# A change to a kernel

A Trainium2 kernel in raw Bass. Each change is traced through the code before it is run; then its result is given, and at the end why.

## The inputs

From the reference program:

~~~python
D_MODEL = 1024
BATCH = 1
SEQ = 1024
DEPTH = 1
HEAD_DIM = 64
N_SB_HEADS = 8
N_FOX_HEADS = 8
D_SB = N_SB_HEADS * HEAD_DIM
D_FOX = N_FOX_HEADS * HEAD_DIM
D_MIX = D_SB + D_FOX
D_IN = 3 * D_SB + 3 * D_FOX + D_MIX + N_FOX_HEADS
Q_BLOCK = 128
EPS = 1e-6
kernel_name = "hybrid_stickbreaking_fox_adaln"
_drawn_inputs = setup_inputs
def setup_inputs(seed: int = 0) -> dict:
    key = jax.random.key(seed)
    ks = jax.random.split(key, 12)
    x = jax.random.normal(ks[0], (BATCH, SEQ, D_MODEL), jnp.float32)
    c = jax.random.normal(ks[1], (BATCH, D_MODEL), jnp.float32)
    w_ada = jax.random.normal(ks[2], (DEPTH, D_MODEL, 3 * D_MODEL), jnp.float32) * (0.1 * D_MODEL ** -0.5)
    b_ada = jax.random.normal(ks[3], (DEPTH, 3 * D_MODEL), jnp.float32) * 0.02
    g_norm = 1.0 + 0.02 * jax.random.normal(ks[4], (DEPTH, D_MODEL), jnp.float32)
    w_in = jax.random.normal(ks[5], (DEPTH, D_MODEL, D_IN), jnp.float32) * (D_MODEL ** -0.5)
    b_f = (jnp.linspace(1.0, 6.0, N_FOX_HEADS, dtype=jnp.float32)[None, :]
           + 0.1 * jax.random.normal(ks[6], (DEPTH, N_FOX_HEADS), jnp.float32))
    g_grp = 1.0 + 0.02 * jax.random.normal(ks[7], (DEPTH, D_MIX), jnp.float32)
    w_out = jax.random.normal(ks[8], (DEPTH, D_MIX, D_MODEL), jnp.float32) * (D_MIX ** -0.5)
    g_final = 1.0 + 0.02 * jax.random.normal(ks[9], (D_MODEL,), jnp.float32)
    return {"x": x, "c": c, "w_ada": w_ada, "b_ada": b_ada, "g_norm": g_norm,
            "w_in": w_in, "b_f": b_f, "g_grp": g_grp, "w_out": w_out, "g_final": g_final}
def setup_inputs(seed=0):
    import zlib
    import numpy as np
    out = dict(_drawn_inputs(seed))
    spreads = {}
    factors = {'g_norm': 3.303, 'g_grp': 5.587, 'g_final': 2.848}
    for name, (base, spread) in spreads.items():
        noise = np.random.default_rng([zlib.crc32(name.encode()), seed]).standard_normal(out[name].shape)
        drawn = base * np.exp(spread * noise) if base else spread * noise
        out[name] = __import__('jax').numpy.asarray(drawn.astype(out[name].dtype))
    for name, factor in factors.items():
        out[name] = (out[name] * factor).astype(out[name].dtype)
    return out
~~~

## The kernel

This version passes the check below. Parts that the changes do not touch are left out, as marked.

~~~python
from contextlib import ExitStack
import numpy as np
import concourse.bass as bass
from concourse import mybir
def hybrid_trunk_kernel(nc, x, x_t, c, w_ada_t, const_cols, w_blocks, w_f, w_out, g_final, identity, out):
    fp32 = mybir.dt.float32
    fp32r = mybir.dt.float32r
    bf16 = mybir.dt.bfloat16
    ALU = mybir.AluOpType
    ACT = mybir.ActivationFunctionType
    P = 128
    SEQ, D = x.shape
    HD = 64
    DC = D // P
    TB = SEQ // P
    HALF = 512
    NHALF = SEQ // HALF
# ... lines 18 to 24 left out
    SCALE = HD ** -0.5
# ... lines 26 to 38 left out
    blocks = [(0, "q"), (0, "k"), (0, "v"), (-1, "f")]
    for p in range(PAIRS):
        if p + 1 < PAIRS:
            blocks += [(p + 1, "q"), (p + 1, "k"), (p, "g"), (p + 1, "v")]
        else:
# ... lines 44 to 50 stand in the diff
    k_units = [i for i, u in enumerate(units) if u[1] == "k"]
    def w_block(p, kind):
        t, j = p % 2, p // 2
        group = 6 + t if kind == "g" else 3 * t + "qkv".index(kind)
        return w_blocks[group * (N_TYPE // P) + j]
    first_pieces = [(0, 0), (0, 1), (0, 2)]
    for d in range(3, DC):
        first_pieces += [(1, d - 3), (0, d)]
    first_pieces += [(1, d) for d in range(DC - 3, DC)]
# ... lines 60 to 86 left out
    LO_UNITS = numbered([u for u in units if u[1] != "v"])
    LAST = PAIRS - 1
    Y_SPLIT = numbered([LAST - 1, LAST])
    jobs = [("w", h, m) for h in range(NHALF) for m in range(DC)]
    jobs += [("y", h, m) for m in range(LAST - 2) for h in range(NHALF)]
# ... lines 92 to 111 left out
    with ctx:
        def sb(name, shape, dt=fp32):
            return ctx.enter_context(nc.sbuf_tensor(name, shape, dt))
# ... lines 115 to 118 left out
        w_split_dram = nc.dram_tensor("w_split_scratch", (NHALF, 2, P, DC, HALF), fp32, kind="Internal").ap()
# ... lines 120 to 122 left out
        h_hi = sb("h_hi", [P, DC, SEQ], fp32r)
        w_raw = sb("w_raw", [P, DC, P])
        w_f_raw = sb("w_f_raw", [P, DC, 8])
        w_hi = sb("w_hi", [P, 2, DC, P], fp32r)
        w_lo = sb("w_lo", [P, 2, DC, P], fp32r)
        def sb_with_early(name, shape, early_shapes):
            base = (nc.sbuf_base + 31) // 32 * 32
            whole = sb(name, shape, fp32r)
# ... lines 131 to 140 left out
        h_lo, (_, x_rows) = sb_with_early("h_lo", [P, DC, SEQ], [[P, DC // 2, SEQ], [P, DC // 2, SEQ]])
# ... lines 142 to 145 left out
        work = sb("work", [P, 9, SEQ])
        U = [work[:, 0, :], work[:, 1, :]]
        R = [work[:, 2, :], work[:, 3, :]]
# ... lines 149 to 152 left out
        sq_sum = sb("sq_sum", [P, 2, SEQ])
        spare = sb("spare", [P, 2, HALF])
        gate_half = spare[:, 0, :]
        o_shift = spare[:, 1, :].rearrange("p (s n) -> p s n", s=2)
        ident = sb("ident", [P, P])
        ident_bf = sb("ident_bf", [P, P], bf16)
        mask_f = sb("mask_f", [P, 2, P])
# ... lines 160 to 166 stand in the diff
        g_grp_sb = small[:, 56:64]
# ... lines 168 to 173 stand in the diff
        rms_t = small[:, 128:144]
        ss_o = small[:, 144:160]
        b_f_sb = small[0:8, 64:65]
        row_max = small[:, 164:168]
        neg_max = small[:, 168:170]
        row_sum = small[:, 170:172]
        row_inv = small[:, 172:174]
        bf_neg = small[0:8, 174:175]
        ss_last = small[:, 175:176]
        psum = ctx.enter_context(nc.psum_tensor("psum", [P, 8, 512], fp32))
        PROJ = [psum[:, i, :] for i in range(8)]
        SCORE = [psum[:, 2, :], psum[:, 3, :], psum[:, 4, :]]
        TRANS = [psum[:, 5, :], psum[:, 6, :]]
        OUT = psum[:, 7, :]
# ... lines 188 to 202 left out
        s_ada = sem("s_ada")
        s_b1 = sem("s_b1")
        s_acol = sem("s_acol")
# ... lines 206 to 208 left out
        s_hhi = sem("s_hhi")
# ... lines 210 to 213 left out
        s_wraw = sem("s_wraw")
        s_wearly = [sem(f"s_wearly{i}") for i in range(3)]
        s_fzero = sem("s_fzero")
        s_whi = sem("s_whi")
        s_wlo = sem("s_wlo")
        s_proj = sem("s_proj")
# ... lines 220 to 269 left out
        s_finh = sem("s_finh")
        s_fin = sem("s_fin")
        s_fsq = sem("s_fsq")
        s_done = sem("s_done")
        s_xr = [sem(f"s_xr{i}") for i in range(TB)]
# ... lines 275 to 281 stand in the diff
            return x_late[:, d, :] if th else work[:, d // 2, (d % 2) * HALF:(d % 2 + 1) * HALF]
        def x_room(th, d):
            return x_late[:, d:d + 2, :] if th else work[:, d // 2, :].rearrange("p (a n) -> p a n", a=2)
        def raw_of(b):
            return (w_raw[:], w_early[:, 0], w_early[:, 1], w_f_raw[:])[b] if b < N_FIRST else w_raw[:]
        def w_parts(b):
            if b in (2, 3):
                flat = stacks[:, 1, :, :, :].rearrange("p h s (c n) -> p (h s) c n", n=P)
                return flat[:, 2 * (b - 2)], flat[:, 2 * (b - 2) + 1]
            return w_hi[:, b % 2], w_lo[:, b % 2]
# ... lines 292 to 304 left out
        w_flat = w_raw[:].rearrange("p c n -> p (c n)")
# ... lines 306 to 326 left out
        def _(sp):
            sp.dma_start(CUM[0], c[0:1, :].partition_broadcast(P)).then_inc(s_c, 16)
            def load_w(b):
                sp.wait_ge(s_wlo, 1 if b == N_FIRST else b)
                sp.dma_start(w_raw[:], w_block(*blocks[b])).then_inc(s_wraw, 16)
            def load_ada(n):
                if n == 6:
                    sp.wait_ge(s_cact, 1)
                before = ada_slot_before(n)
                if before is not None:
                    sp.wait_ge(s_ada, before + 1)
# ... lines 338 to 340 left out
            def load_x(th, j):
                sp.dma_start(x_room(th, 2 * j),
                             x_t[th, 2 * j:2 * j + 2].rearrange("c p n -> p c n")).then_inc(s_x[4 * th + j], 16)
            for j in range(4):
# ... lines 345 to 350 stand in the diff
                sp.dma_start(x_rows[:, t, :], x_tiles[4 + t]).then_inc(s_xrow[t], 16)
            for n in range(2, 6):
                load_ada(n)
            for j in range(4):
# ... lines 355 to 357 left out
            load_w(N_FIRST)
            for n in range(2 * DC, 2 * DC + LATE_SLOTS):
                load_ada(n)
            def store_gate():
                sp.wait_ge(s_gate, 1)
                sp.dma_start(gate_dram.rearrange("a (b p) -> p (a b)", p=P), a_cols,
                             allow_slow_non_contiguous=True).then_inc(s_gst, 16)
            def load_job(n):
                kind, half, m = jobs[n]
                cols = slice(half * HALF, (half + 1) * HALF)
                slot = n % 2
                if (n - 1) // DC != n // DC and kind == "w":
# ... lines 370 to 372 left out
                    sp.dma_start(gate_half, gate_dram[0:1, cols].partition_broadcast(P)).then_inc(s_grow, 16)
# ... lines 374 to 381 left out
                sp.dma_start(R[slot][:, 0:HALF], src[:, cols]).then_inc(s_jld[slot], 16)
# ... lines 383 to 420 left out
            for g in range(UNITS):
                p, i = g // STEPS, g % STEPS
                b = N_FIRST + 4 * p + i // 4 + 1
                if i % 4 == 0 and b < len(blocks):
# ... lines 425 to 479 left out
        def _(pool):
            nc.gpsimd.memset(mask_f[:], 0.0).then_inc(s_mask, 1)
            nc.gpsimd.memset(w_parts(N_FIRST - 1)[0].bitcast(fp32), 0.0).then_inc(s_fzero, 1)
            pool.wait_ge(s_mask, 1)
            nc.gpsimd.affine_select(out=mask_f[:, 0, :], in_=mask_f[:, 0, :], compare_op=ALU.is_gt, fill=MASKED,
                                    base=0, pattern=[[-1, P]], channel_multiplier=1).then_inc(s_mask, 1)
# ... lines 486 to 504 stand in the diff
                piece, hi = R[slot][:, 0:HALF], R[slot][:, HALF:2 * HALF]
                pool.wait_ge(s_jld[slot], 16 * (n // 2 + 1))
                if kind == "w":
                    pool.wait_ge(s_grow, 16 * (half + 1))
                    nc.gpsimd.tensor_tensor(piece, piece, gate_half, ALU.mult).then_inc(s_jsc, 1)
                    pool.wait_ge(s_jsc, n + 1)
                nc.gpsimd.tensor_scalar(hi.bitcast(fp32r), piece, 1.0, 1.0, ALU.mult, ALU.mult).then_inc(s_jhi, 1)
                pool.wait_ge(s_jhi, n + 1)
                nc.gpsimd.tensor_tensor(piece.bitcast(fp32r), piece, hi, ALU.subtract).then_inc(s_jlo, 1)
            def split_quarter(k):
                width = SEQ // QUARTERS
                piece, hi = gate_half[:, 0:width], gate_half[:, width:2 * width]
                pool.wait_ge(s_qld, 16 * (k + 1))
                nc.gpsimd.tensor_scalar(hi.bitcast(fp32r), piece, 1.0, 1.0, ALU.mult, ALU.mult).then_inc(s_qhi, 1)
                pool.wait_ge(s_qhi, k + 1)
                nc.gpsimd.tensor_tensor(piece.bitcast(fp32r), piece, hi, ALU.subtract).then_inc(s_qlo, 1)
            def load_y_parts(m):
# ... lines 522 to 529 left out
                elif m < 4:
                    hi, lo = y_parts(m)
                    pool.dma_start(lo, y_split_dram[m, :, 0, :]).then_inc(s_ypl[m], 16)
                    pool.dma_start(hi, y_split_dram[m, :, 1, :]).then_inc(s_ypl[m], 16)
                else:
                    pool.dma_start(stacks[:, 1, 0, 0:2, :], y_split_dram[m]).then_inc(s_ypl[m], 16)
            def load_wo(kind, half):
                rows = slice(kind * DC // 2, (kind + 1) * DC // 2)
# ... lines 538 to 545 stand in the diff
                nc.gpsimd.tensor_tensor(U[g % 2][:, 0:n - 1], U[g % 2][:, 0:n - 1], R[g % 2][:, 1:n],
                                        ALU.mult).then_inc(s_prob, 1)
            def fx_probs(g):
                n = (g % TB + 1) * P
                pool.wait_ge(s_inv, FX_UNIT[g])
                nc.gpsimd.tensor_scalar(U[g % 2][:, 0:n], U[g % 2][:, 0:n], row_inv[:, g % 2:g % 2 + 1], 1.0,
                                        ALU.mult, ALU.mult).then_inc(s_prob, 1)
            def gate_pair(p):
                pool.wait_ge(s_pvd, (p + 1) * STEPS // 2)
                pool.wait_ge(s_plo, LO_UNITS[p, "g", 1])
                nc.gpsimd.tensor_tensor(G_T, G_T, O_T, ALU.mult).then_inc(s_y, 1)
            def add_squares(p):
                pool.wait_ge(s_sqa, p + 1)
                nc.gpsimd.tensor_tensor(sq_sum[:, p % 2, :], sq_sum[:, p % 2, :], VT, ALU.add).then_inc(s_sq, 1)
            split_w(N_FIRST)
            sb_probs(0)
            sb_probs(1)
            for g in range(UNITS):
# ... lines 564 to 572 left out
                b = N_FIRST + 4 * p + i // 4 + 1
                if i % 4 == 0 and b < len(blocks):
                    split_w(b)
                before = (p, i - 1)
                if before in JOB_AT:
                    do_job(JOB_AT[before])
                if before in QUARTER_AT:
                    split_quarter(QUARTER_AT[before])
# ... lines 581 to 586 left out
                if p == LAST:
# ... lines 588 to 593 left out
                    if i == 6:
                        pool.wait_ge(s_proj, len(units))
# ... lines 596 to 603 left out
                        pool.wait_ge(s_score, S_PIECE[LAST * STEPS + TB - 1, 1])
                        load_y_parts(5)
            pool.wait_ge(s_pvd, GROUPS)
            pool.wait_ge(s_t, T_ITEM["T", UNITS - 1, 1])
            nc.gpsimd.tensor_tensor(SQUARES, O_T, O_T, ALU.mult).then_inc(s_sq, 1)
# ... lines 609 to 615 stand in the diff
            nc.scalar.activation(CUM[1], CUM[0], ACT.Sigmoid).then_inc(s_csig, 1)
            act.wait_ge(s_ones, 1)
            nc.scalar.activation(root_first, ones, ACT.Sqrt)
            def x_squares():
                for d in range(DC):
                    if d % 2 == 0:
                        act.wait_ge(s_x[d // 2], 16)
                    if d >= 2:
                        act.wait_ge(s_xadd, max(1, d - 2))
                    nc.scalar.activation(x_sq[:, d % 2, :], x_tile(0, d), ACT.Square).then_inc(s_xsq, 1)
            def row_squares(t):
                act.wait_ge(s_xrow[t], 16)
                nc.scalar.activation(x_rows[:, t, :], x_rows[:, t, :], ACT.Square,
                                     accum_out=ss_x[:, 4 + t:5 + t]).then_inc(s_ssx, 1)
            def x_roots(h):
                act.wait_ge(s_rv, h + 1)
                nc.scalar.activation(rms_s[:, 4 * h:4 * h + 4], rms_v[:, 4 * h:4 * h + 4], ACT.Sqrt).then_inc(s_rs, 1)
            def roots_down(h):
                act.wait_ge(s_rdown, h + 1)
                nc.scalar.activation(roots[:, h, :], psum[:, ROOT_BANK[h], :], ACT.Copy).then_inc(s_rall, 1)
            def split_first_w(b):
                hi = w_parts(b)[0]
                if b == 0:
                    act.wait_ge(s_wraw, 16)
                else:
                    act.wait_ge(s_wearly[b - 1], 16)
                if blocks[b][1] == "f":
# ... lines 643 to 653 stand in the diff
                st = p % 2
                cols = slice(th * HALF, (th + 1) * HALF)
                if first:
                    act.wait_ge(s_proj, u + 1)
                if kind == "k":
                    for a in range(2):
                        src = bank[a * HD:(a + 1) * HD, :]
                        if a == 0 and first or a == 1 and second:
                            nc.scalar.activation(stacks[0:HD, st, a, 1, cols], src, ACT.Copy)
                            nc.scalar.activation(stacks[HD:P, st, a, 1, cols], src,
# ... lines 664 to 667 left out
                if kind == "q":
                    nc.scalar.activation(stacks[0:HD, st, 0, 0, cols], bank[0:HD, :], ACT.Copy, scale=SCALE)
                    nc.scalar.activation(stacks[0:HD, st, 1, 0, cols], bank[HD:P, :], ACT.Copy,
                                         scale=SCALE).then_inc(s_phi, 1)
                elif kind == "v":
                    if p >= 4:
                        act.wait_ge(s_sq, squares_added(p - 2))
                    nc.scalar.activation(VT[:, cols], bank, ACT.Copy).then_inc(s_phi, 1)
                elif kind == "g":
                    if p == LAST:
                        act.wait_ge(s_wlo, len(blocks))
# ... lines 679 to 682 left out
                    nc.scalar.activation(gate_of(p)[:, cols], bank, ACT.Sigmoid).then_inc(s_phi, 1)
                else:
                    nc.scalar.activation(CUM[1][0:8, cols], bank[F_LO:F_LO + 8, :], ACT.Copy).then_inc(s_phi, 1)
            def scores_out(g):
                for j, (a, e) in enumerate(pieces(g)):
                    if is_sb(g):
# ... lines 689 to 696 left out
                        nc.scalar.activation(R[g % 2][:, a:e], bank, ACT.Sigmoid, scale=-1.0).then_inc(s_sig, 1)
                if not is_sb(g):
                    n = (g % TB + 1) * P
                    act.wait_ge(s_max, FX_UNIT[g])
                    nc.scalar.activation(U[g % 2][:, 0:n], U[g % 2][:, 0:n], ACT.Exp, bias=neg_max[:, g % 2:g % 2 + 1],
# ... lines 702 to 712 left out
            def vt_out(p, j):
                n = T_ITEM["V", p, j]
                act.wait_ge(s_t, n)
                if (p, j) == (1, 0):
                    act.wait_ge(s_ada, 3 * DC)
                bank = TRANS[(n - 1) % 2].rearrange("p (b d) -> p b d", d=P)
                for a in range(2):
                    last = nc.scalar.activation(v_stack[:, p % 2, a, 4 * j:4 * j + 4, 0:HD],
                                                bank[:, :, a * HD:(a + 1) * HD], ACT.Copy)
                last.then_inc(s_thi, 1)
# ... lines 723 to 734 left out
            def last_squares():
                assert D == 2 ** (2 * (D.bit_length() // 2))
                t = TB - 1
                for half, done, sums in ((0, s_finh, ss_x[:, t:t + 1]), (1, s_fin, ss_last)):
                    act.wait_ge(done, 1 if half == 0 else TB)
                    place = (t % 2) * D + half * HALF
                    nc.scalar.activation(pt_hi[:].rearrange("p a n -> p (a n)")[:, place:place + HALF],
                                         RES[t][:, half * HALF:(half + 1) * HALF], ACT.Square, scale=D ** -0.5,
# ... lines 743 to 745 left out
                                     ACT.Sqrt).then_inc(s_rs, 1)
            def final_square(t):
                act.wait_ge(s_fin, t + 1)
                nc.scalar.activation(pt_hi[:].rearrange("p a n -> p (a n)")[:, (t % 2) * D:(t % 2 + 1) * D], RES[t],
                                     ACT.Square, accum_out=ss_x[:, t:t + 1]).then_inc(s_fsq, 1)
# ... lines 751 to 774 stand in the diff
                act.wait_ge(s_plo, LO_UNITS[-1, "f", 1])
                nc.scalar.activation(CUM[1][0:8, :], G_T[0:8, :], ACT.Abs, bias=b_f_sb).then_inc(s_fa, 1)
                act.wait_ge(s_fa, 1)
                nc.scalar.activation(CUM[1][0:8, :], CUM[1][0:8, :], ACT.Exp, scale=-1.0).then_inc(s_fa, 1)
                act.wait_ge(s_fa, 2)
# ... lines 780 to 786 stand in the diff
                p, i = g // STEPS, g % STEPS
                u = 2 * N_FIRST + 8 * p + i // 2
                if p == LAST and i == SUMS_AT + 1:
                    act.wait_ge(s_rv, 3)
                    nc.scalar.activation(rms_s[:, 0:TB], rms_v[:, 0:TB], ACT.Sqrt).then_inc(s_rs, 1)
# ... lines 792 to 805 left out
                if i % 2 == 1 and u < len(units):
                    proj_out(u, second=False)
                if i % 2 == 0 and 2 * N_FIRST < u < len(units) + 1:
# ... lines 809 to 825 left out
        def _(dve):
            refined = [0]
            def inverse_root(y, v, s, t, number):
# ... lines 829 to 832 left out
                nc.vector.tensor_tensor(t, y, y, ALU.mult).then_inc(s_rn, 1)
                dve.wait_ge(s_rn, steps + 2)
                nc.vector.tensor_tensor(t, t, v, ALU.mult).then_inc(s_rn, 1)
                dve.wait_ge(s_rn, steps + 3)
                nc.vector.tensor_scalar(t, t, -0.5, 1.5, ALU.mult, ALU.add).then_inc(s_rn, 1)
                dve.wait_ge(s_rn, steps + 4)
                nc.vector.tensor_tensor(y, y, t, ALU.mult).then_inc(s_rn, 1)
                dve.wait_ge(s_rn, steps + 5)
                refined[0] += 5
            def mean_square(v, ss, n):
                nc.vector.tensor_scalar(v, ss, 1.0 / n, EPS, ALU.mult, ALU.add).then_inc(s_rv, 1)
            def x_roots(h):
                if h == 0:
                    dve.wait_ge(s_xsum, 1)
                    mean_square(rms_v[:, 0:4], psum[:, SUM_BANK, 0:4], D)
                else:
                    dve.wait_ge(s_ssx, 4)
                    mean_square(rms_v[:, 4:8], ss_x[:, 4:8], D)
                dve.wait_ge(s_rv, h + 1)
                inverse_root(rms_y[:, 4 * h:4 * h + 4], rms_v[:, 4 * h:4 * h + 4], rms_s[:, 4 * h:4 * h + 4],
                             rms_t[:, 4 * h:4 * h + 4], h + 1)
                for t in range(4):
                    last = nc.vector.tensor_scalar(root_diag[:, 1 - h, t * P:(t + 1) * P], ident[:],
                                                   rms_y[:, 4 * h + t:4 * h + t + 1], None, ALU.mult)
                last.then_inc(s_diag, 1)
# ... lines 858 to 864 left out
            nc.vector.tensor_tensor(CUM[0], CUM[0], CUM[1], ALU.mult).then_inc(s_cact, 1)
            dve.wait_ge(s_cact, 1)
            def ada_column(n):
                stage = ada_stage(n)
                dve.wait_ge(s_wa[ada_slot(n)], 16 * ada_loads(n))
                col = ada_column_of(n)
# ... lines 871 to 886 stand in the diff
                dve.wait_ge(s_x[4 * th + d // 2], 16)
                dve.wait_ge(s_acol, d + 1)
                if n >= 2:
                    dve.wait_ge(s_hlo, n - 1)
                nc.vector.scalar_tensor_tensor(out=spare[:, n % 2, :], in0=x_tile(th, d), scalar=a_cols[:, d:d + 1],
                                               in1=roots[:, th, :], op0=ALU.mult, op1=ALU.mult).then_inc(s_xscaled, 1)
            def h_lo_piece(n):
# ... lines 894 to 900 stand in the diff
                p, kind, th = units[u]
                bank = PROJ[proj_bank(u)]
                st = p % 2
                cols = slice(th * HALF, (th + 1) * HALF)
                if kind == "v":
                    return
                if kind == "k":
                    for a in range(2):
                        if a == 0 and first or a == 1 and second:
# ... lines 910 to 913 left out
                            for half in range(2):
                                last = nc.vector.tensor_tensor(
                                    stacks[half * HD:(half + 1) * HD, st, a, 2, cols], bank[a * HD:(a + 1) * HD, :],
                                    stacks[0:HD, st, a, 1, cols].bitcast(fp32), ALU.subtract)
                            if a == 1:
                                last.then_inc(s_plo, 1)
# ... lines 920 to 923 left out
                if kind == "q":
                    for a in range(2):
                        last = nc.vector.scalar_tensor_tensor(
                            out=stacks[HD:P, st, a, 0, cols], in0=bank[a * HD:(a + 1) * HD, :], scalar=SCALE,
                            in1=stacks[0:HD, st, a, 0, cols].bitcast(fp32), op0=ALU.mult, op1=ALU.subtract)
                    last.then_inc(s_plo, 1)
                elif kind == "g":
                    gate = gate_of(p)[:, cols]
                    nc.vector.scalar_tensor_tensor(out=gate, in0=bank, scalar=g_grp_sb[:, p_col(p):p_col(p) + 1],
                                                   in1=gate, op0=ALU.mult, op1=ALU.mult).then_inc(s_plo, 1)
                else:
                    nc.vector.tensor_tensor(G_T[0:8, cols], bank[0:8, :], CUM[1][0:8, cols],
                                            ALU.add).then_inc(s_plo, 1)
            def p_col(p):
                return (p % 2) * (PAIRS // 2) + p // 2
            def scores_out(g):
                n = (g % TB + 1) * P
                if is_sb(g):
                    dve.wait_ge(s_sig, SB_PIECE[g, len(pieces(g)) - 1])
                    nc.vector.tensor_tensor_scan(R[g % 2][:, 0:n][:, ::-1], R[g % 2][:, 0:n][:, ::-1],
                                                 R[g % 2][:, 0:n][:, ::-1], 1.0, ALU.mult,
# ... lines 945 to 953 left out
                for j, (a, e) in enumerate(pieces(g)):
                    dve.wait_ge(s_score, S_PIECE[g, j])
                    nc.vector.tensor_tensor_reduce(
                        out=U[slot][:, a:e], in0=SCORE[(S_PIECE[g, j] - 1) % 3][:, 0:e - a],
                        in1=CUM[unit(g)[1]][:, a:e], scale=1.0, scalar=LOWEST, op0=ALU.add, op1=ALU.max,
# ... lines 959 to 965 left out
            def values_out(q):
# ... lines 967 to 972 left out
                nc.vector.tensor_tensor(O_T[a * HD:(a + 1) * HD, qb * P:(qb + 2) * P], OUT[0:HD, 0:2 * P],
                                        o_shift[a * HD:(a + 1) * HD, q % 2, :], ALU.add).then_inc(s_pvd, 1)
            def vt_out(p, j):
# ... lines 976 to 978 left out
                for a in range(2):
                    last = nc.vector.tensor_tensor(v_stack[:, p % 2, a, 4 * j:4 * j + 4, HD:P],
                                                   bank[:, :, a * HD:(a + 1) * HD],
                                                   v_stack[:, p % 2, a, 4 * j:4 * j + 4, 0:HD].bitcast(fp32),
                                                   ALU.subtract)
                last.then_inc(s_tfree, 1)
            def squares_out(p):
# ... lines 986 to 989 left out
                cols = slice((p % 2) * TB, (p % 2 + 1) * TB)
                nc.vector.tensor_tensor(ss_o[:, cols], TRANS[(n - 1) % 2][:, 0:TB], ss_o[:, cols],
                                        ALU.add).then_inc(s_tfree, 1)
            def pt_out(g):
                for j, (a, e) in enumerate(tgroups(g)):
# ... lines 995 to 998 left out
                    nc.vector.tensor_tensor(pt_lo[:, a:e, q0:q0 + P], bank, pt_hi[:, a:e, q0:q0 + P].bitcast(fp32),
                                            ALU.subtract).then_inc(s_tfree, 1)
            def sb_part_out(n):
# ... lines 1002 to 1006 left out
                nc.vector.scalar_tensor_tensor(out=half, in0=PROJ[n % 2], scalar=rms_y[:, t:t + 1], in1=half,
                                               op0=ALU.mult, op1=ALU.add).then_inc(s_osb, 1)
            def forget_sums():
                nc.vector.tensor_scalar(bf_neg, b_f_sb, -1.0, None, ALU.mult).then_inc(s_f, 1)
                dve.wait_ge(s_f, 1)
                dve.wait_ge(s_fa, 1)
                nc.vector.tensor_scalar(G_T[0:8, :], G_T[0:8, :], -1.0, bf_neg, ALU.mult, ALU.add).then_inc(s_f, 1)
# ... lines 1014 to 1017 left out
                nc.vector.tensor_tensor_scan(CUM[0][0:8, :], G_T[0:8, :], CUM[1][0:8, :], 0.0, ALU.add,
                                             ALU.add).then_inc(s_f, 1)
            def split_y(m, source):
                hi, lo = y_parts(m)
                n = Y_SPLIT[m]
                nc.vector.tensor_copy(hi, source).then_inc(s_yhi, 1)
                dve.wait_ge(s_yhi, n)
                nc.vector.tensor_tensor(lo, source, hi.bitcast(fp32), ALU.subtract).then_inc(s_ylo, 1)
# ... lines 1026 to 1032 stand in the diff
                    dve.wait_ge(s_xadd, d - 1)
                nc.vector.tensor_tensor(root_diag[:, 0, :], x_sq[:, 0, :] if d == 1 else root_diag[:, 0, :],
# ... lines 1035 to 1055 stand in the diff
                p, i = g // STEPS, g % STEPS
                if g + 1 < UNITS and not is_sb(g + 1):
                    inverse_sum(g + 1)
                u = 2 * N_FIRST + 8 * p + i // 2
                if p == LAST and i > SB_FROM:
# ... lines 1061 to 1070 left out
                if p == 0 and i == GATE_FROM + DC:
                    dve.wait_ge(s_ada, 3 * DC)
                    nc.vector.scalar_tensor_tensor(out=a_cols[:], in0=ada[:, 2 * DC:3 * DC], scalar=1.0,
                                                   in1=b_ada_sb[:, 2 * DC:3 * DC], op0=ALU.add,
                                                   op1=ALU.add).then_inc(s_gate, 1)
# ... lines 1076 to 1090 left out
                if i % 2 == 1 and u < len(units):
                    proj_out(u, second=False)
                if i % 2 == 0 and 2 * N_FIRST < u < len(units) + 1:
# ... lines 1094 to 1097 left out
            nc.vector.tensor_tensor(GATE_LAST, GATE_LAST, O_T, ALU.mult).then_inc(s_y, 1)
# ... lines 1099 to 1105 left out
            def add_parts(t):
# ... lines 1107 to 1113 left out
                if t == TB - 1:
                    for half, in_psum, done in ((0, s_oph, s_finh), (1, s_op, s_fin)):
                        dve.wait_ge(in_psum, 1 if half == 0 else TB)
                        nc.vector.scalar_tensor_tensor(out=tile[:, half, :], in0=psum[:, 2 * (t % 4) + half, :],
                                                       scalar=rms_y[:, TB + t:TB + t + 1], in1=tile[:, half, :],
                                                       op0=ALU.mult, op1=ALU.add).then_inc(done, 1)
                    return
                nc.vector.scalar_tensor_tensor(out=tile, in0=psum[:, 2 * (t % 4):2 * (t % 4) + 2, :],
                                               scalar=rms_y[:, TB + t:TB + t + 1], in1=tile, op0=ALU.mult,
                                               op1=ALU.add).then_inc(s_fin, 1)
            def mean_of_tile(t):
                if t == TB - 1:
                    dve.wait_ge(s_fsq, TB + 1)
                    nc.vector.scalar_tensor_tensor(out=row_max[:, t % 2:t % 2 + 1], in0=ss_x[:, t:t + 1], scalar=EPS,
                                                   in1=ss_last, op0=ALU.add, op1=ALU.add).then_inc(s_rv, 1)
# ... lines 1129 to 1131 left out
            def final_norm(t):
# ... lines 1133 to 1135 left out
                for cols in [slice(0, D)] if t < TB - 1 else [slice(0, HALF), slice(HALF, D)]:
                    nc.vector.scalar_tensor_tensor(out=RES[t][:, cols], in0=RES[t][:, cols],
                                                   scalar=row_inv[:, slot:slot + 1], in1=CUM[1][:, cols],
                                                   op0=ALU.mult, op1=ALU.mult).then_inc(s_done, 1)
# ... lines 1140 to 1148 left out
        def _(pe):
            pe.wait_ge(s_id, 16)
            def sum_x_squares():
                pe.wait_ge(s_xadd, DC - 1)
                for t in range(4):
                    last = nc.tensor.matmul(psum[:, SUM_BANK, t:t + 1], root_diag[:, 0, t * P:(t + 1) * P], ones,
                                            start=True, stop=True)
                last.then_inc(s_xsum, 1)
            def spread_roots(th):
                pe.wait_ge(s_diag, th + 1)
                nc.tensor.matmul(psum[:, ROOT_BANK[th], :], ones_square[:], root_diag[:, 1 - th, :], start=True,
                                 stop=True).then_inc(s_rdown, 1)
            def first_piece(n):
                th, d = first_pieces[n]
                cols = slice(th * HALF, (th + 1) * HALF)
# ... lines 1164 to 1173 stand in the diff
                    nc.tensor.matmul(bank, hi, h_hi[:, d, cols], start=(d == 0), stop=False)
                    if blocks[b][1] != "f":
                        nc.tensor.matmul(bank, lo, h_hi[:, d, cols], start=False, stop=False)
                    if d == DC - 1:
                        pe.wait_ge(s_hlo, n + 1)
                        nc.tensor.matmul(bank, hi, h_lo[:, d, cols], start=False, stop=True).then_inc(s_proj, 1)
# ... lines 1180 to 1187 stand in the diff
                b = block_no[p, kind]
                bank = PROJ[proj_bank(u)]
                cols = slice(th * HALF, (th + 1) * HALF)
                if first == 0:
                    pe.wait_ge(s_wlo, b + 1)
                    earlier = [v for v in range(u) if proj_bank(v) == proj_bank(u)]
                    if earlier:
                        before = units[earlier[-1]]
                        if before[1] == "v":
                            pe.wait_ge(s_phi, earlier[-1] + 1)
                        else:
                            pe.wait_ge(s_plo, LO_UNITS[before])
                for c_ in range(first, last_chunk):
                    hi, lo = (w[:, c_, :] for w in w_parts(b))
                    nc.tensor.matmul(bank, hi, h_hi[:, c_, cols], start=(c_ == 0), stop=False)
                    nc.tensor.matmul(bank, hi, h_lo[:, c_, cols], start=False, stop=False)
                    last = nc.tensor.matmul(bank, lo, h_hi[:, c_, cols], start=False, stop=(c_ == DC - 1))
                if last_chunk == DC:
                    last.then_inc(s_proj, 1)
            def scores(g):
# ... lines 1208 to 1211 left out
                if g == 2:
                    pe.wait_ge(s_phi, unit_no[0, "v", 0] + 1)
                if g == 4 or g % STEPS == 0 and g > 0:
                    pe.wait_ge(s_plo, LO_UNITS[p, "k", 1])
                for j, (c0, c1) in enumerate(pieces(g)):
                    n = S_PIECE[g, j]
                    bank = SCORE[(n - 1) % 3]
                    if n > 3:
                        before = piece_list[n - 4]
                        if is_sb(before[0]):
                            pe.wait_ge(s_sig, SB_PIECE[before])
                        else:
                            pe.wait_ge(s_logit, FX_PIECE[before])
                    diagonal = c1 == (qb + 1) * P
                    nc.tensor.matmul(bank[:, 0:c1 - c0], q, stacks[:, p % 2, a, 1, c0:c1], start=True, stop=False)
                    last = nc.tensor.matmul(bank[:, 0:c1 - c0], q, stacks[:, p % 2, a, 2, c0:c1], start=False,
                                            stop=not diagonal)
                    if diagonal:
                        last = nc.tensor.matmul(bank[:, c1 - c0 - P:c1 - c0], ident_bf[:],
                                                mask_bf[:, 0 if is_sb(g) else 1, :], start=False, stop=True)
                    last.then_inc(s_score, 1)
# ... lines 1233 to 1237 left out
            def transpose_v(p, j):
                pe.wait_ge(s_phi, unit_no[p, "v", j] + 1)
# ... lines 1240 to 1242 left out
                for k in range(4):
                    last = nc.tensor.transpose(bank[:, k * P:(k + 1) * P],
                                               VT[:, (4 * j + k) * P:(4 * j + k + 1) * P], ident[:])
                last.then_inc(s_t, 1)
            def transpose_probs(g):
# ... lines 1248 to 1250 left out
                for j, (a, e) in enumerate(tgroups(g)):
                    bank = next_bank(("T", g, j))
                    for k in range(a, e):
                        last = nc.tensor.transpose(bank[:, (k - a) * P:(k - a + 1) * P],
                                                   U[g % 2][:, k * P:(k + 1) * P], ident[:])
                    last.then_inc(s_t, 1)
            def sum_squares(p):
# ... lines 1258 to 1260 left out
                for t in range(TB):
                    last = nc.tensor.matmul(bank[:, t:t + 1], squares[:, t * P:(t + 1) * P], ones, start=True, stop=True)
                last.then_inc(s_t, 1)
            def values(q):
# ... lines 1265 to 1267 left out
                if q == 0:
                    pe.wait_ge(s_phi, unit_no[0, "v", 1] + 1)
                if q >= 1:
                    pe.wait_ge(s_pvd, q)
                for k in range(qb + 2):
                    c0 = 0 if k <= qb else P
                    for n, src in enumerate((pt_hi, pt_lo)):
                        last = nc.tensor.matmul(OUT[:, c0:2 * P], v_stack[:, p % 2, a, k, :], src[:, k, c0:2 * P],
                                                start=(k == 0 and n == 0), stop=(k == qb + 1 and n == 1))
                last.then_inc(s_pv, 1)
            def out_products(bank, kind, t, half, pairs):
                for j in pairs:
                    m = kind * (PAIRS // 2) + j
                    hi, lo = y_parts(2 * j + kind)
                    yh, yl = hi[:, t * P:(t + 1) * P], lo[:, t * P:(t + 1) * P]
                    cols = slice(half * HALF, (half + 1) * HALF)
                    for k, (y_, w_) in enumerate(((yh, h_hi), (yh, h_lo), (yl, h_hi))):
                        last = nc.tensor.matmul(psum[:, bank, :], y_, w_[:, m, cols], start=(j == 0 and k == 0),
                                                stop=(j == PAIRS // 2 - 1 and k == 2))
                return last
# ... lines 1288 to 1301 left out
            def fx_part(t, pairs):
# ... lines 1303 to 1314 left out
                for half in range(2):
                    last = out_products(2 * (t % 4) + half, 1, t, half, pairs)
                    if t == TB - 1 and half == 0:
                        last.then_inc(s_oph, 1)
                if pairs[-1] == PAIRS // 2 - 1:
                    last.then_inc(s_op, 1)
# ... lines 1321 to 1331 left out
            for g in range(UNITS):
                p, i = g // STEPS, g % STEPS
                u = 2 * N_FIRST + 8 * p + i // 2
                if 0 < g and u < len(units) and (p + 1 < PAIRS or i < 4):
# ... lines 1336 to 1363 left out
def kernel(x, c, w_ada, b_ada, g_norm, w_in, b_f, g_grp, w_out, g_final):
    import concourse.bacc as bacc
    from concourse.bass_utils import run_bass_kernel_spmd
    def columns(v):
        return np.ascontiguousarray(np.asarray(v).reshape(-1, 128).T)
# ... lines 1369 to 1378 left out
    consts = np.ascontiguousarray(np.concatenate([columns(b_ada), columns(g_norm), columns(g_grp), b_f_rows], 1))
# ... lines 1380 to 1398 left out
~~~

## The check

Each version is built for the chip and then run in the instruction-level simulator with its race detector on. The run must end, and the outputs must be finite and agree with the reference within bounds. A version can fail by a data race, a semaphore race, a deadlock, NaN or inf, wrong values, a read of memory that it has not written, or a refusal by the build. The simulator fills memory that was never written with NaN and refuses most reads of bytes that still belong to an earlier tile.

## Change 1, to the kernel above

~~~diff
--- before.py
+++ after.py
@@ -44,7 +44,8 @@
             blocks += [(p, "g")]
     N_FIRST = 4
     F_LO = 32
-    units = [(p, kind, h) for h in range(NHALF) for p, kind in blocks[:N_FIRST]]
+    units = [(p, kind, 0) for p, kind in blocks[:N_FIRST]]
+    units += [(p, kind, 1) for p, kind in (blocks[0], blocks[3], blocks[1], blocks[2])]
     units += [(p, kind, h) for p, kind in blocks[N_FIRST:] for h in range(NHALF)]
     block_no = {b: i for i, b in enumerate(blocks)}
     unit_no = {u: i for i, u in enumerate(units)}
@@ -160,7 +161,7 @@
         mask_bf = sb("mask_bf", [P, 2, P], bf16)
         ones_square = sb("ones", [P, P])
         ones = ones_square[:, 0:1]
-        small = sb("small", [P, 192])
+        small = sb("small", [P, 200])
         ada = small[:, 0:24]
         b_ada_sb = small[:, 24:48]
         g_norm_sb = small[:, 48:56]
@@ -168,6 +169,7 @@
         a_cols = small[:, 176:184]
         root_first = small[:, 184:185]
         ss_x = small[:, 72:80]
+        shift = small[:, 192:200]
         rms_v = small[:, 80:96]
         rms_s = small[:, 96:112]
         rms_y = small[:, 112:128]
@@ -275,7 +277,7 @@
         s_store = [sem(f"s_store{i}") for i in range(TB)]
         block = ctx.enter_context(nc.Block())
         def proj_bank(u):
-            return (2, 3, 4, 5, 0, 1, 7, 6)[u] if u < 2 * N_FIRST else u % 2
+            return (2, 3, 4, 5, 0, 6, 1, 7)[u] if u < 2 * N_FIRST else u % 2
         SUM_BANK = 0
         ROOT_BANK = (1, 6)
         def x_tile(th, d):
@@ -345,6 +347,7 @@
                 load_x(0, j)
             for n in range(2):
                 load_ada(n)
+            sp.dma_start(w_raw[:], w_block(0, "q")).then_inc(s_wraw, 16)
             sp.dma_start(w_early[:, 0], w_block(0, "k")).then_inc(s_wearly[0], 16)
             sp.dma_start(w_early[:, 1], w_block(0, "v")).then_inc(s_wearly[1], 16)
             for t in range(4):
@@ -486,19 +489,13 @@
             nc.gpsimd.affine_select(out=mask_f[:, 1, :], in_=mask_f[:, 1, :], compare_op=ALU.is_ge, fill=MASKED,
                                     base=0, pattern=[[-1, P]], channel_multiplier=1).then_inc(s_mask, 1)
             def split_w(b):
-                if b >= N_FIRST:
-                    before = b - N_FIRST if b < N_FIRST + 2 else b - 2
-                    pool.wait_ge(s_proj, unit_no[blocks[before] + (1,)] + 1)
+                before = b - N_FIRST if b < N_FIRST + 2 else b - 2
+                pool.wait_ge(s_proj, unit_no[blocks[before] + (1,)] + 1)
                 hi, lo = w_parts(b)
-                if b >= N_FIRST:
-                    pool.wait_ge(s_wraw, 16 * (b - N_FIRST + 2))
-                    nc.gpsimd.tensor_scalar(hi, w_raw[:], 1.0, 1.0, ALU.mult, ALU.mult).then_inc(s_whi, 1)
+                pool.wait_ge(s_wraw, 16 * (b - N_FIRST + 2))
+                nc.gpsimd.tensor_scalar(hi, w_raw[:], 1.0, 1.0, ALU.mult, ALU.mult).then_inc(s_whi, 1)
                 pool.wait_ge(s_whi, b + 1)
-                if blocks[b][1] == "f":
-                    nc.gpsimd.tensor_tensor(hi[:, :, F_LO:F_LO + 8], raw_of(b), hi[:, :, 0:8].bitcast(fp32),
-                                            ALU.subtract).then_inc(s_wlo, 1)
-                    return
-                nc.gpsimd.tensor_tensor(lo, raw_of(b), hi.bitcast(fp32), ALU.subtract).then_inc(s_wlo, 1)
+                nc.gpsimd.tensor_tensor(lo, w_raw[:], hi.bitcast(fp32), ALU.subtract).then_inc(s_wlo, 1)
             def do_job(n):
                 kind, half, m = jobs[n]
                 slot = n % 2
@@ -538,8 +535,6 @@
                 cols = slice(half * HALF, (half + 1) * HALF)
                 pool.dma_start(h_lo[:, rows, cols], w_split_dram[half, 0, :, rows, :]).then_inc(s_wol[2 * kind + half], 16)
                 pool.dma_start(h_hi[:, rows, cols], w_split_dram[half, 1, :, rows, :]).then_inc(s_wol[2 * kind + half], 16)
-            for b in range(N_FIRST):
-                split_w(b)
             def sb_probs(g):
                 n = (g % TB + 1) * P
                 pool.wait_ge(s_scan, SB_UNIT[g])
@@ -609,7 +604,6 @@
         @block.scalar
         def _(act):
             act.dma_start(ident[:], identity).then_inc(s_id, 16)
-            act.dma_start(w_raw[:], w_block(0, "q")).then_inc(s_wraw, 16)
             act.dma_start(small[:, 24:65], const_cols).then_inc(s_const, 16)
             act.dma_start(w_f_raw[:], w_f).then_inc(s_wearly[2], 16)
             act.wait_ge(s_c, 16)
@@ -643,11 +637,19 @@
                     act.wait_ge(s_fzero, 1)
                     hi = hi[:, :, 0:8]
                 nc.scalar.activation(hi, raw_of(b), ACT.Copy).then_inc(s_whi, 1)
+            def norm_columns(d):
+                act.wait_ge(s_b1, 1)
+                act.wait_ge(s_ada, 2 * d + 2)
+                nc.scalar.activation(shift[:, d:d + 1], ada[:, d:d + 1], ACT.Identity, bias=b_ada_sb[:, d:d + 1])
+                nc.scalar.activation(a_cols[:, d:d + 1], ada[:, DC + d:DC + d + 1], ACT.Identity,
+                                     bias=b_ada_sb[:, DC + d:DC + d + 1],
+                                     scale=g_norm_sb[:, d:d + 1]).then_inc(s_acol, 1)
             def h_piece(n):
                 th, d = first_pieces[n]
                 act.wait_ge(s_xscaled, n + 1)
+                act.wait_ge(s_acol, d + 1)
                 nc.scalar.activation(h_hi[:, d, th * HALF:(th + 1) * HALF], spare[:, n % 2, :], ACT.Identity,
-                                     bias=ada[:, d:d + 1]).then_inc(s_hhi, 1)
+                                     bias=shift[:, d:d + 1]).then_inc(s_hhi, 1)
             def proj_out(u, first=True, second=True):
                 p, kind, th = units[u]
                 bank = PROJ[proj_bank(u)]
@@ -751,24 +753,29 @@
                 act.wait_ge(s_rv, 5 + t)
                 nc.scalar.activation(row_sum[:, t % 2:t % 2 + 1], row_max[:, t % 2:t % 2 + 1],
                                      ACT.Sqrt).then_inc(s_rs, 1)
+            x_squares()
+            norm_columns(0)
+            x_roots(0)
             split_first_w(0)
-            x_squares()
             split_first_w(1)
-            x_roots(0)
+            roots_down(0)
             split_first_w(2)
-            row_squares(0)
-            row_squares(1)
-            roots_down(0)
             split_first_w(3)
             for n in range(2 * DC):
-                if n == 1:
-                    row_squares(2)
-                    row_squares(3)
-                if n == 2:
-                    x_roots(1)
                 if first_pieces[n] == (1, 0):
                     roots_down(1)
                 h_piece(n)
+                if n < 2:
+                    norm_columns(n + 1)
+                if n == 0:
+                    row_squares(0)
+                    row_squares(1)
+                    row_squares(2)
+                    row_squares(3)
+                if n == 1:
+                    x_roots(1)
+                if 2 <= n < 2 * DC - 2 and first_pieces[n + 2][0] == 0:
+                    norm_columns(first_pieces[n + 2][1])
             for u in range(N_FIRST):
                 proj_out(u)
             def forget_sums():
@@ -780,7 +787,7 @@
                 nc.scalar.activation(CUM[1][0:8, :], CUM[1][0:8, :], ACT.Ln, bias=1.0).then_inc(s_fa, 1)
             scores_out(0)
             scores_out(1)
-            for u in (4, 7, 5, 6):
+            for u in range(N_FIRST, 2 * N_FIRST):
                 proj_out(u)
             vt_out(0, 0)
             for g in range(UNITS):
@@ -871,16 +878,17 @@
                 nc.vector.tensor_tensor_reduce(out=stage, in0=stage, in1=CUM[0], scale=1.0, scalar=0.0,
                                                op0=ALU.mult, op1=ALU.add,
                                                accum_out=ada[:, col:col + 1]).then_inc(s_ada, 1)
-            def norm_columns(d):
-                dve.wait_ge(s_ada, 2 * d + 2)
-                nc.vector.tensor_tensor(ada[:, d:d + 1], ada[:, d:d + 1], b_ada_sb[:, d:d + 1], ALU.add)
-                nc.vector.scalar_tensor_tensor(out=a_cols[:, d:d + 1], in0=ada[:, DC + d:DC + d + 1],
-                                               scalar=b_ada_sb[:, DC + d:DC + d + 1], in1=g_norm_sb[:, d:d + 1],
-                                               op0=ALU.add, op1=ALU.mult).then_inc(s_acol, 1)
             dve.wait_ge(s_const, 16)
-            nc.vector.tensor_scalar(b_ada_sb[:, DC:2 * DC], b_ada_sb[:, DC:2 * DC], 1.0, None,
-                                    ALU.add).then_inc(s_b1, 1)
-            dve.wait_ge(s_b1, 1)
+            nc.vector.scalar_tensor_tensor(out=b_ada_sb[:, DC:2 * DC], in0=b_ada_sb[:, DC:2 * DC], scalar=1.0,
+                                           in1=g_norm_sb, op0=ALU.add, op1=ALU.mult).then_inc(s_b1, 1)
+            def split_first_w(b):
+                hi, lo = w_parts(b)
+                dve.wait_ge(s_whi, b + 1)
+                if blocks[b][1] == "f":
+                    nc.vector.tensor_tensor(hi[:, :, F_LO:F_LO + 8], raw_of(b), hi[:, :, 0:8].bitcast(fp32),
+                                            ALU.subtract).then_inc(s_wlo, 1)
+                    return
+                nc.vector.tensor_tensor(lo, raw_of(b), hi.bitcast(fp32), ALU.subtract).then_inc(s_wlo, 1)
             def scale_x(n):
                 th, d = first_pieces[n]
                 dve.wait_ge(s_rall, th + 1)
@@ -894,7 +902,7 @@
                 th, d = first_pieces[n]
                 dve.wait_ge(s_hhi, n + 1)
                 cols = slice(th * HALF, (th + 1) * HALF)
-                nc.vector.scalar_tensor_tensor(out=h_lo[:, d, cols], in0=spare[:, n % 2, :], scalar=ada[:, d:d + 1],
+                nc.vector.scalar_tensor_tensor(out=h_lo[:, d, cols], in0=spare[:, n % 2, :], scalar=shift[:, d:d + 1],
                                                in1=h_hi[:, d, cols].bitcast(fp32), op0=ALU.add,
                                                op1=ALU.subtract).then_inc(s_hlo, 1)
             def proj_out(u, first=True, second=True):
@@ -1026,7 +1034,6 @@
             def columns(d):
                 ada_column(2 * d)
                 ada_column(2 * d + 1)
-                norm_columns(d)
             for d in range(1, DC):
                 dve.wait_ge(s_xsq, d + 1)
                 if d >= 2:
@@ -1035,21 +1042,30 @@
                                         x_sq[:, d % 2, :], ALU.add).then_inc(s_xadd, 1)
             columns(0)
             x_roots(0)
+            split_first_w(0)
+            split_first_w(1)
+            scale_x(0)
             columns(1)
-            scale_x(0)
-            for n in range(2 * DC):
+            scale_x(1)
+            h_lo_piece(0)
+            split_first_w(2)
+            split_first_w(3)
+            columns(2)
+            scale_x(2)
+            h_lo_piece(1)
+            x_roots(1)
+            columns(3)
+            for n in range(2, 2 * DC):
                 if n + 1 < 2 * DC:
                     scale_x(n + 1)
                 h_lo_piece(n)
-                if n == 0:
-                    x_roots(1)
-                if n + 2 < 2 * DC and first_pieces[n + 2][0] == 0:
-                    columns(first_pieces[n + 2][1])
+                if n + 3 < 2 * DC and first_pieces[n + 3][0] == 0:
+                    columns(first_pieces[n + 3][1])
             for u in (0, 1, 3):
                 proj_out(u)
             scores_out(0)
             scores_out(1)
-            for u in (4, 7, 5):
+            for u in range(N_FIRST, 2 * N_FIRST):
                 proj_out(u)
             vt_out(0, 0)
             for g in range(UNITS):
@@ -1164,10 +1180,9 @@
                 pe.wait_ge(s_hhi, n + 1)
                 if (th, d) == (1, 0):
                     pe.wait_ge(s_rall, 2)
-                last = None
-                for b in range(N_FIRST):
-                    u = N_FIRST * th + b
-                    bank = PROJ[proj_bank(u)]
+                order = [block_no[units[u][0:2]] for u in range(N_FIRST * th, N_FIRST * (th + 1))]
+                for b in order:
+                    bank = PROJ[proj_bank(unit_no[blocks[b] + (th,)])]
                     if n == 0:
                         pe.wait_ge(s_wlo, b + 1)
                     hi, lo = (w[:, d, :] for w in w_parts(b))
@@ -1180,8 +1195,8 @@
                 if d == DC - 1:
                     return
                 pe.wait_ge(s_hlo, n + 1)
-                for b in range(N_FIRST):
-                    bank = PROJ[proj_bank(N_FIRST * th + b)]
+                for b in order:
+                    bank = PROJ[proj_bank(unit_no[blocks[b] + (th,)])]
                     nc.tensor.matmul(bank, w_parts(b)[0][:, d, :], h_lo[:, d, cols], start=False, stop=False)
             def proj(u, first, last_chunk):
                 p, kind, th = units[u]
~~~

### Trace

1. Diff in order.
- `units`: half 1 now runs q, f, k, v.
- `small` grows from 192 to 200 columns; `shift = small[:, 192:200]` is new.
- `proj_bank`: entries 5, 6 and 7 become 6, 1, 7.
- SP now issues the first `w_raw` load; the ACT queue loses it.
- Pool `split_w` keeps only b ≥ 4; its first four trips go.
- ACT gains `norm_columns` (writes `shift`, `a_cols`, increments `s_acol`); `h_piece` takes `shift` as bias. The ACT prologue is reordered, and its second-half `proj_out` runs 4..7.
- DVE loses `norm_columns`, folds g into `b_ada_sb[:, DC:2*DC]`, gains `split_first_w` and is reordered; its `proj_out` runs 4..7.
- PE `first_piece` follows `order`.

2. Do the banks and the `s_proj` counts match? units[4..7] = q1, f1, k1, v1 on banks 0, 6, 1, 7, the same bank per kind as before. For th=1, `order` = [0, 3, 1, 2], and `unit_no[blocks[b] + (th,)]` gives units 4, 5, 6, 7. At d = 7, `.then_inc(s_proj, 1)` therefore fires in unit order, and `act.wait_ge(s_proj, u + 1)` meets the right bank. The last piece, n=15, is (1,7), so all units 0..3 precede 4..7. `SUM_BANK` 0 and `ROOT_BANK` 1 and 6 are reused by q1, k1 and f1. PE waits `s_rall` 2 at (1,0), and that count lies behind the DVE read of the sums and both ACT `roots_down`.

3. Do `s_plo` and `s_phi` counts match? `LO_UNITS` numbers q0, k0, f0, q1, f1, k1 as 1..6. DVE runs 0, 1, 3, then 4, 5, 6 (7 is v and returns), which is that order. `LO_UNITS[-1,"f",1]` = 5 covers f1's write of `G_T` and its read of `CUM[1]`. PE's `LO_UNITS[p, "k", 1]` = 6 covers k1. ACT evicts 0..7 in order, so v1's wait is 8 and is exact. Old ACT order 4,7,5,6 put v1 eighth against a wait of 7, and old DVE order put k1 sixth against a wait of 5; both looser counts become exact here. For proj u=8 on bank 0, `earlier[-1]` is 4, wait 4. For u=9 on bank 1 it is 6, wait 6. `next_bank` and the guards on the first TRANS items are left out.

4. Weights: who writes, reads and frees? ACT writes hi for b=0..3 and raises `s_whi` to 4. DVE waits `s_whi` b+1, writes lo (or columns 32:40 of f's hi), and raises `s_wlo` to 4. Pool's zeroing of f's hi precedes ACT through `act.wait_ge(s_fzero, 1)`, and DVE inherits that through `s_whi` 4. PE waits `s_wlo` 1..4 at n=0.
Can Pool's increments for b=4 mix with the first four on `s_whi` and `s_wlo`? Pool first waits `s_proj` ≥ 5, and PE reached that only after `s_wlo` 4. No mixing.

5. Is `w_hi[:, 0]` free for b=4? `before` = 0, wait `unit_no[0,q,1]` + 1 = 5; q comes first in `order`, and its increment sits on its last matmul. For b=5, `before` = 1, wait 7, after f and k. Block 6 uses `before` 4, outside the change.
`w_raw`: SP's first load needs no wait. `load_w(4)` waits `s_wlo` ≥ 1, after both ACT and DVE have read block 0's raw data; Pool then waits `s_wraw` 32. Closed. What later overlays `w_early` is in lines left out, but its last readers finish before PE's n=0 wait.

6. Are `shift` and `a_cols` right and ordered? `s_b1` follows (b+1)*g; ACT then computes ada*g + (b+1)*g = (ada+b+1)*g, the old value. The constants come through `dve.wait_ge(s_const, 16)` and then `s_b1`. ACT waits `s_ada` 2d+2 for both columns. Per-partition scale and bias pointers are legal on ACTIVATE, per the Trainium skill's ScalarE page.
Same-engine read: does `h_piece` read `shift` stale? It waits `s_acol` d+1, raised by the `a_cols` instruction issued after the `shift` one; that page's queue is FIFO, and the wait spans the completed later instruction. DVE `scale_x` waits `s_acol`, and `h_lo_piece` waits `s_hhi`, which follows the read of `shift` on ACT. Columns 192:200 overlap no printed slice. The added 32 bytes per partition are small.

7. Do the calls cover every d in time? ACT: d=0 early, d=1 after n=0, d=2 after n=1, then n=2, 4, 6, 8, 10 give `first_pieces[n+2]` = (0,3)..(0,7). Each precedes its own pieces, and `s_acol` counts in d order. DVE `columns`: 0..3 explicitly, then n=3, 5, 7, 9 give 4..7. `scale_x(6)` at n=5 needs d=4, issued at n=3. Good.

8. Does any wait close a cycle?
- ACT `norm_columns(0)` needs `s_b1` and `columns(0)`, both on DVE after the squares sum. ACT's squares precede it. Fine.
- DVE `x_roots(0)` needs `s_xsum` and ACT's root, which follows `norm_columns(0)`.
- DVE splits 0 and 1 need ACT splits 0 and 1; `scale_x(0)` needs `roots_down(0)`, whose diagonal was already made.
- ACT `h_piece(0)`, then `norm_columns(1)`, needs `columns(1)`, which follows `scale_x(0)`. DVE `scale_x(1)` then has `s_acol` 2.
- DVE splits 2 and 3 need ACT work placed before `h_piece(0)`.
- ACT row squares, `h_piece(1)`, `norm_columns(2)`: `columns(2)` waits on none of these. `scale_x(2)` needs `s_acol` 3 and `s_hlo` 1.
- ACT `x_roots(1)` needs DVE `x_roots(1)`, placed after `h_lo_piece(1)`, which needs only `h_piece(1)`.
- `norm_columns(3)` after `h_piece(2)` needs `columns(3)`, placed just before the loop. `scale_x(3)` needs `s_rall` 2: DVE diagonal, PE `spread_roots(1)`, ACT `roots_down(1)` at n=3, whose predecessors are done. PE's call order is left out. `scale_x(3)` before `h_lo_piece(2)` already needed that call before piece 2 finished, and pieces 0 and 1 need nothing later.
- A middle trip, n=8: `scale_x(9)` waits `s_hlo` 8, reached at n=7.
No cycle.

9. Early overlays: `x_rows` sits in the upper half of `h_lo`. The first write there is d=4 at n=6; DVE `x_roots(1)` has already waited `s_ssx` 4, after the row squares. `spare` alternates by n%2 with `scale_x(n)` waiting `s_hlo` n-1; `scale_x(1)` uses the other slot while piece 0 is live. `root_diag[:, 0]` is rewritten only after `s_xsum`. Closed.

10. Operands: the DVE splits start at partition 0 in SBUF on both inputs, so the quadrant-hang condition of the VectorE page does not arise; outputs are SBUF fp32r. The s_b1 instruction works in place over equal [P, 8] patterns.

11. Weighing: no fault found. The riskiest new access is the bias read of `shift` by `h_piece` and `h_lo_piece`, closed by `act.wait_ge(s_acol, d + 1)` and `dve.wait_ge(s_hhi, n + 1)`. Residual risk lies in unseen lines: early overlays and the first TRANS guards. The forecast is a pass.

Verdict before the run: it passes the check (chance of passing: 85 in 100).

### Result

The version passed the check.

## Why change 1 passed

A near version deadlocked:

~~~text
DeadlockException: Deadlock detected!
simulate(): machine quiescent with 16 timeline(s) still parked — deadlock:
  Core 0: DVE waits for ACT, ACT waits for DVE.
  Core 0: DVE is stuck at I-2743 (EventSemaphore, just before kernel.py:898): s_rall (Sem119) is 1 and must be >= 2. ACT I-1114 (Activation, kernel.py:629) would add 1, but comes 2 instructions after I-1111, where ACT is stuck.
  Core 0: ACT is stuck at I-1111 (Activation, kernel.py:643): s_ada (Sem133) is 6 and must be >= 8. DVE I-9290 (ISA, kernel.py:877) would add 1, but comes 5 instructions after I-2743, where DVE is stuck; 17 more instructions would add to it.
[cut]
~~~

From that version to this one:

~~~diff
--- before.py
+++ after.py
@@ -762,9 +762,10 @@
             split_first_w(2)
             split_first_w(3)
-            norm_columns(1)
             for n in range(2 * DC):
                 if first_pieces[n] == (1, 0):
                     roots_down(1)
                 h_piece(n)
+                if n < 2:
+                    norm_columns(n + 1)
                 if n == 0:
                     row_squares(0)
@@ -774,5 +775,5 @@
                 if n == 1:
                     x_roots(1)
-                if n + 2 < 2 * DC and first_pieces[n + 2][0] == 0:
+                if 2 <= n < 2 * DC - 2 and first_pieces[n + 2][0] == 0:
                     norm_columns(first_pieces[n + 2][1])
             for u in range(N_FIRST):
@@ -1054,10 +1055,11 @@
             h_lo_piece(1)
             x_roots(1)
+            columns(3)
             for n in range(2, 2 * DC):
                 if n + 1 < 2 * DC:
                     scale_x(n + 1)
                 h_lo_piece(n)
-                if n + 2 < 2 * DC and first_pieces[n + 2][0] == 0:
-                    columns(first_pieces[n + 2][1])
+                if n + 3 < 2 * DC and first_pieces[n + 3][0] == 0:
+                    columns(first_pieces[n + 3][1])
             for u in (0, 1, 3):
                 proj_out(u)
~~~

The easiest place to break was the circle between the two queues at piece 3, `first_pieces[3]` = (1, 0). ACT runs `h_piece(2)`, then `norm_columns(3)`, which waits `s_ada` ≥ 8, and only at n=3 `roots_down(1)`, which raises `s_rall` to 2. DVE runs `scale_x(3)`, which waits `s_rall` ≥ 2, in its first loop trip, n=2.

The bare `columns(3)` after DVE's `x_roots(1)` keeps it right: the seventh and eighth `s_ada` increments are issued before `scale_x(3)`.

The near version lacked that line. Its loop called `columns(3)` at n=2 behind `scale_x(3)`, since `first_pieces[4]` = (0, 3). Only `columns(0)` to `columns(2)` had run, so `s_ada` stood at 6. The message shows ACT at I-1111 with 6 against 8, and DVE at I-2743 with `s_rall` 1 against 2; I-1114 in `roots_down` stands behind I-1111. The offset `n + 3` then supplies d=4 to 7 at n=3, 5, 7 and 9.

The deciding rule comes from the code and the message: neither engine reaches an increment placed behind its own unmet wait. The other hunks move `norm_columns(1)` and `norm_columns(2)`, which take no part in this cycle.

The trace in hindsight. The forecast was right. Step 8 decided it: `norm_columns(3)` "needs `columns(3)`, placed just before the loop". Step 7's recount of d holds.

Step 8 is false in "both on DVE after the squares sum": the `s_b1` instruction stands before the `for d in range(1, DC)` loop, and only `columns(0)` follows it. The cycle check survives.

Step 6 is false in "that page's queue is FIFO": the ScalarE page does not say so; the PSUM and TensorE pages do.

Steps 3, 5, 8 and 11 left doubts on omitted lines: the first TRANS guards, the `w_early` overlay and PE's call order. The simulator pass settles these for its run, not for the chip.

To carry over. When per-column work is split between two in-order engines, list both queues around the first piece that needs the other half's data, and check that each awaited increment is issued before any wait of the producer on something that the consumer issues behind its own wait for that increment.
